# A change to a kernel

A Trainium2 kernel in raw Bass. Each change is traced through the code before it is run; then its result is given, and at the end why.

## The inputs

From the reference program:

~~~python
D_MODEL = 2048
BATCH = 1
SEQ = 256
DEPTH = 1
HEAD_DIM = 128
N_HEADS_DSA = 8
N_HEADS_MOBA = 8
KV_LATENT = 256
IDX_HEADS = 16
IDX_DIM = 64
DSA_TOPK_MAX = 256
MOBA_BLOCK = 256
MOBA_TOPK_MAX = 3
N_MEM = 256
N_HEADS_MEM = 4
D_FF = -(-8 * D_MODEL // (3 * 256)) * 256
ATTN_Q_BLOCK = 128
MOBA_Q_BLOCK = 64
DSA_WIDTH = N_HEADS_DSA * HEAD_DIM
MOBA_WIDTH = N_HEADS_MOBA * HEAD_DIM
MEM_WIDTH = N_HEADS_MEM * HEAD_DIM
SPLIT_SIZES = (DSA_WIDTH, KV_LATENT, IDX_HEADS * IDX_DIM, IDX_DIM, IDX_HEADS,
               MOBA_WIDTH, MOBA_WIDTH, MOBA_WIDTH, D_MODEL, D_MODEL)
IN_WIDTH = sum(SPLIT_SIZES)
ALPHA = (2.0 * DEPTH) ** 0.25
BETA = (8.0 * DEPTH) ** -0.25
LN_EPS = 1e-5
CHUNK = 64
Q_BLOCK = 128
N_HEADS = 4
BRANCH_W = N_HEADS * HEAD_DIM
N_BRANCH = 3
LEFT_CHUNKS = 8
BAND = (LEFT_CHUNKS + 1) * CHUNK
MAX_REL = 128
N_REL = 2 * MAX_REL + 1
QKVG_COLS = N_BRANCH * 4 * BRANCH_W
IN_COLS = QKVG_COLS + N_HEADS + N_BRANCH * D_MODEL
EPS = 1e-6
NEG = -1e30
def setup_inputs(seed=0):
    out = dict(first_inputs(seed))
    for name, value in second_inputs(seed + 1).items():
        if name != "x":
            out[name + "_2"] = value
    return out
def setup_inputs(seed=0):
    import zlib
    import numpy as np
    out = dict(_drawn_inputs(seed))
    spreads = {}
    factors = {'b_gate': 8.0,
     'kv_norm_g': 8.0,
     'idx_k_norm_g': 8.0,
     'idx_k_norm_b': 8.0,
     'norm_g_2': 7.067,
     'b_f_2': 64.0,
     'b_gate_2': 8.0,
     'qk_norm_g_2': 8.0}
    for name, (base, spread) in spreads.items():
        noise = np.random.default_rng([zlib.crc32(name.encode()), seed]).standard_normal(out[name].shape)
        drawn = base * np.exp(spread * noise) if base else spread * noise
        out[name] = __import__('jax').numpy.asarray(drawn.astype(out[name].dtype))
    for name, factor in factors.items():
        out[name] = (out[name] * factor).astype(out[name].dtype)
    return out
~~~

## The kernel

This version passes the check below. Parts that the changes do not touch are left out, as marked.

~~~python
from contextlib import ExitStack, contextmanager
import concourse.bass as bass
from concourse import mybir
F32 = mybir.dt.float32
F32R = mybir.dt.float32r
ACT = mybir.ActivationFunctionType
ALU = mybir.AluOpType
AX = mybir.AxisListType
ds = bass.ds
P = 128
S = 256
R = S // P
D = 2048
KT = D // P
HD = 128
NB = 512
GK = 2
SLOTS = 4
# ... lines 19 to 21 left out
LAT, IDX_H, IDX_D = 256, 16, 64
# ... lines 23 to 37 left out
C_QIDX = C_LAT + LAT
# ... lines 39 to 45 left out
KIDX_W = IDX_D + IDX_H
FIRST_W = LAT + KIDX_W
# ... lines 48 to 62 left out
FED_X = ({5: 0, 6: 1}, {j: j + 2 for j in range(6)})
# ... lines 64 to 69 left out
class Counts:
    def __init__(self, engine, per):
        self.engine, self.per, self.local, self.loop_at = engine, per, {}, None
        self.base = {name: 1 for names in TOKENS.values() for name in names}
    def value(self, name, back=0):
        fixed = self.base.get(name, 0) + self.local.get(name, 0) - back
        if self.loop_at is None:
            return fixed
        i, key = self.loop_at
        step = self.per.get((key, name), 0)
        assert fixed > 0 or step == 0 or self.per.get("counting"), (key, name, fixed)
        return fixed + i * step if step else fixed
    def next(self, name, n=1):
        self.local[name] = self.local.get(name, 0) + n
        return self.value(name)
    def mark(self, mark, name):
        self.per[("mark", mark)] = self.value(name)
    def at(self, mark):
        return self.per.get(("mark", mark), 1)
# ... lines 89 to 104 left out
def slot_of(g):
    k = g - (G_B2 - 4)
    if not 0 <= k < 2 * (SLOTS + MORE):
        return g % SLOTS, SLOTS
    k %= SLOTS + MORE
    return (SLOTS + k if k < MORE else (G_B2 - 4 + k - MORE) % SLOTS), SLOTS + MORE
def some(value):
    return not isinstance(value, int) or value > 0
def two_blocks(nc, a, out, per):
    ctx = ExitStack()
    with ctx:
        def sb(name, shape, dt=F32):
            return ctx.enter_context(nc.sbuf_tensor("b_" + name, shape, dt))
        sems = {}
        def sem(name):
            if name not in sems:
                sems[name] = ctx.enter_context(nc.semaphore("s_" + name))
            return sems[name]
# ... lines 123 to 130 stand in the diff
        ones = sb("ones", [P, P])
        causal = sb("causal", [P, CW])
# ... lines 133 to 164 left out
        def shared(*shapes):
            with ExitStack() as own:
                return [own.enter_context(nc.sbuf_tensor("b_" + n, s, t)) for n, s, t in shapes]
# ... lines 168 to 192 left out
        (qkm_t, vm, qi_t, qd_t, oh, ol, gate_a) = shared(
            ("qkm_t", [P, 2 * H_MOBA, S], F32), ("vm", [P, R, H_MOBA * HD], F32),
            ("qi_t", [P, IDX_H // 2, S], F32), ("qd_t", [P, H_DSA, S], F32),
            ("oh", [P, H_DSA, S], F32R), ("ol", [P, H_DSA, S], F32R), ("gate_a", [P, R, D], F32))
        (_, _, v_dsa) = shared(
            ("pad1", [P, 2 * H_MOBA, S], F32), ("pad2", [P, R, H_MOBA * HD], F32),
# ... lines 199 to 206 stand in the diff
        (ff_h, ff_l) = shared(("ff_h", [P, 4 * 4, S], F32R), ("ff_l", [P, 4 * 4, S], F32R))
        (_, more_stage, more_hi, more_lo) = shared(
            ("pad_more", [P, 32 * S], F32), ("more_stage", [P, MORE, GK, NB], F32),
            ("more_hi", [P, MORE, GK, NB], F32R), ("more_lo", [P, MORE, GK, NB], F32R))
        (q2_t, k2_t, v2, s2_t, y_h, y_l, gate2, merged2) = shared(
            ("q2_t", [P, H_B2, S], F32), ("k2_t", [P, H_B2, S], F32), ("v2", [P, R, BR_W], F32),
# ... lines 213 to 218 stand in the diff
        MEM_SC, MEM_PT = (SC, AUX, PT, OT), (TP, TP + 1, SC, AUX)
        mem_exp = (logits[:, 0, :], logits[:, 1, :], nat[:, 0, :], nat[:, 1, :])
        mem_pt = (probs_t[:, :], aux_a[:, :], aux_b[:, :], silu_g[:, 0, :])
        mem_out = [ps[:, bank, 0:S] for bank in (PT, OT, TP, TP + 1)]
        def bank_of(t, normed):
# ... lines 224 to 229 stand in the diff
            return x.rearrange("p a n -> p (a n)")
        def width(g):
            return FIRST_W if isinstance(g, int) and 1 <= g // (KT // GK) < 2 else NB
        def landing(slot):
            return stage[:, slot] if slot < SLOTS else more_stage[:, slot - SLOTS]
        def upper(slot):
            return w_hi[:, slot] if slot < SLOTS else more_hi[:, slot - SLOTS]
        def rest(slot):
            return w_lo[:, slot] if slot < SLOTS else more_lo[:, slot - SLOTS]
        @block.sync
        def _(sp):
            c = Counts("sp", per)
            def group(w, row, col, n=NB):
                slot, ring = slot_of(c.local.get("g", 0) + c.base.get("g", 0))
                back = c.value("g", ring - 1)
                if some(back):
                    sp.wait_ge(sem("lo_done"), back)
                for at, width_, to in ((col, n, 0),) if n == NB else ((C_LAT, LAT, 0), (C_KIDX, KIDX_W, LAT)):
                    src = w[row:row + GK * P, ds(at, width_)].rearrange("(t p) n -> p t n", p=P)
                    sp.dma_start(landing(slot)[:, :, to:to + width_], src).then_inc(sem(f"landed{slot}"), 16)
                c.next("g")
# ... lines 251 to 256 left out
            def x_chunk(n):
                cols = slice(n * NB, (n + 1) * NB)
# ... lines 259 to 277 left out
            for b in range(H_DSA * HD // NB):
                slot = c.value("g") % SLOTS
                sp.wait_ge(sem("lo_done"), c.value("g", SLOTS - 1))
                src = a["w_uv"][b * 4 * LAT:(b + 1) * 4 * LAT, :].rearrange("(h t p) d -> t p h d", p=P, t=GK)
# ... lines 282 to 322 left out
        def _(pool):
# ... lines 324 to 369 left out
            load(row[:, side:side + 2 * MAX_REL + 1], a["rel_bias"], "ext")
            pool.wait_ge(sem("ext"), 16)
            for edge, at in ((row[:, 0:side], side), (row[:, side + 2 * MAX_REL + 1:], side + 2 * MAX_REL)):
# ... lines 373 to 379 stand in the diff
            load(w_uk_st[:, :], a["w_uk"][0:HD, :], "uk")
            with c.loop(pool, "qk_m", 3) as i:
                pool.wait_ge(sem("idx_done"), c.next("idx_done", 4))
                pool.tensor_copy(qi_st[:, :, :], qi_t[:, ds(i * 2 + 2, 2), :]).then_inc(sem("qi_staged"), 1)
# ... lines 384 to 386 left out
            pool.wait_ge(sem("tile_out0"), c.at("v_dsa"))
            pool.wait_ge(sem("tile_out1"), c.at("v_dsa"))
# ... lines 389 to 393 left out
            def stage_heads(name, n, q_src, v_src):
                with c.loop(pool, name, n) as i:
                    pool.wait_ge(sem("s_done"), i + c.at(name + "s"))
                    pool.tensor_copy(q_st[:, :], flat(q_src[:, ds(i, 1), :])).then_inc(sem("q_staged"), 1)
                    pool.wait_ge(sem("o_done"), i + c.at(name + "o"))
                    pool.tensor_copy(v_st[:, :, :], v_src[:, :, ds(i * HD, HD)]).then_inc(sem("v_staged"), 1)
            def merge(name, merged, gate, tiles):
                with c.loop(pool, name, D // NB) as i:
                    cols = ds(i * NB, NB)
                    for r in range(R):
                        pool.wait_ge(sem(f"tile_out{r}"), i + tiles + 1)
# ... lines 405 to 410 stand in the diff
            merge("merge_b", gate_a, gate_b, c.at("ups_b"))
            c.mark("summed1", "summed")
            pool.wait_ge(sem("tile_out1"), c.at("merged"))
            load(vec_a[:, :], rows(a["ln_g"][0, :]), "vec")
            load(vec_b[:, :], rows(a["ln_b"][0, :]), "vec")
            pool.wait_ge(sem("tp_free"), c.at("fed"))
# ... lines 417 to 442 left out
            def weigh(n, r):
                cols = slice(n * NB, (n + 1) * NB)
# ... lines 445 to 448 left out
            for m in range(3):
# ... lines 450 to 459 left out
                else:
                    if m == 1:
                        for g in range(G_FFN, G_FFN + 2):
                            slot, _ = slot_of(g)
                            pool.wait_ge(sem("hi"), g + 1)
                            pool.wait_ge(sem("lo_done"), g)
                            pool.tensor_tensor(rest(slot), landing(slot), upper(slot).bitcast(F32), ALU.subtract)\
                                .then_inc(sem("lo_done"), 1)
# ... lines 468 to 475 left out
                        pool.wait_ge(sem("lo_done"), G_FFN + 3)
# ... lines 477 to 482 left out
                    pool.wait_ge(sem("tp_done"), c.at(f"turned{m}"))
# ... lines 484 to 492 left out
                elif m == 1:
                    for n in range(4):
                        dst, src = ((vec_a, a["ln_g"]), (vec_b, a["ln_b"]))[n // 2]
                        cols = slice(n % 2 * D // 2, (n % 2 + 1) * D // 2)
# ... lines 497 to 499 left out
            pool.wait_ge(sem("ext"), 32)
            for n in range(3):
                pool.wait_ge(sem("tp_free"), c.at(f"q2_{n}"))
                pool.wait_ge(sem("tile_out1"), c.at(f"v2_{n}"))
                stage_heads(f"branch{n}", H_B2, q2_t if n < 2 else k2_t, v2)
                if n < 2:
                    pool.wait_ge(sem("tile_out1"), c.at(f"gates2_{n}"))
                    load(vec_a[:, :], rows(a["b_gate_2"][0, (n + 1) * D:(n + 2) * D]), "vec")
                if n == 0:
                    pool.wait_ge(sem("s_read"), c.at("forget"))
                    pool.wait_ge(sem("tile_out1"), c.at("ups0") + 4)
                    for h in range(H_B2):
                        for lo, hi in TILE_COLS:
                            src = bass.AP(tensor=ext.tensor, offset=ext.offset + h * (2 * S - 1) + P,
# ... lines 514 to 516 left out
                else:
                    merge(f"merge{n}", merged2, gate2, c.at(f"ups{n}"))
                    c.mark(f"summed_b{n}", "summed")
        @block.tensor
# ... lines 521 to 538 stand in the diff
                for r in range(R):
                    half_group(slot, r, kt, first, last, hi, lo, n)
                c.next("g")
            def half_group(slot, r, kt, first, last, hi, lo, n=NB):
# ... lines 543 to 549 left out
                if r == 1:
                    ins.then_inc(sem("w_used"), 1)
                elif last:
                    ins.then_inc(sem("tile0_done"), 1)
            def by_halves(n, kt, first, last, hi, lo, ready=None):
                slots = [slot_of(c.value("g") + i)[0] for i in range(n)]
                for r in range(R):
                    for i in range(n):
                        if ready:
                            ready(r, i)
                        if r == 0:
                            pe.wait_ge(sem("lo_done"), c.next("lo_done"))
                        half_group(slots[i], r, kt + i * GK, first and i == 0, last and i == n - 1, hi, lo)
                c.next("g", n)
            def weights(kts=KT, hi=x_hi, lo=x_lo, n=NB, hook=None, before=None, rows_last=0):
                groups = kts // GK
                for j in range(groups):
                    if before:
                        before(j)
# ... lines 569 to 582 stand in the diff
                    ready(r)
                    for j in range(4):
                        ins = T(ps[:, TP + j // 2, (j % 2) * S + r * P:(j % 2) * S + (r + 1) * P],
                                nat[:, r, j * P:(j + 1) * P], ident[:, :])
                        if r == 1 and j % 2:
                            ins.then_inc(sem("tp_done"), 1)
                c.next("tp_free", 2)
            def left(r):
                pe.wait_ge(sem(f"tile_out{r}"), c.value(f"tile_out{r}"))
# ... lines 592 to 594 left out
            def feed_batch(src, t):
                for kk in range(2):
                    for r in range(R):
                        ins = T(ps[:, TP + t % 2, kk * S + r * P:kk * S + (r + 1) * P],
                                src[:, r, (2 * t + kk) * P:(2 * t + kk + 1) * P], ident[:, :])
                ins.then_inc(sem("tp_done"), 1)
                c.next("tp_free")
# ... lines 602 to 616 stand in the diff
                def after(j):
# ... lines 618 to 626 stand in the diff
                        pe.wait_ge(sem("chunk"), t + 1)
                    elif t in (4, 6):
                        pe.wait_ge(sem("late_chunk"), t // 2 - 1)
                return by_chunk
            def feed_normed(m, hook=None):
                fed = c.value("tp_free")
                pe.wait_ge(sem("tp_free"), fed)
# ... lines 634 to 643 left out
                            turn_rows(t, r).then_inc(sem("tp_done"), 1)
# ... lines 645 to 650 left out
                                ins.then_inc(sem("tp_done"), 1)
                            c.next("tp_free", 2)
                        keep_warm(LN_FILL[2 * r + 1])
                    pe.wait_ge(sem("tp_free"), fed + 2 * r + i + 1)
                by_halves(2, 0, True, False, x_hi, x_lo, ready=rows_ready)
                for j in range(2, KT // GK):
                    pe.wait_ge(sem("tp_free"), fed + 4 + j - 1)
# ... lines 658 to 684 left out
            def outputs():
# ... lines 686 to 688 left out
                weigh(OT, 0, v_st[:, 0, :], v_st[:, 1, :]).then_inc(sem("o_done"), 1)
# ... lines 690 to 692 left out
            pe.wait_ge(sem("ident"), 1)
            def x_landed(t):
# ... lines 695 to 708 stand in the diff
                pe.wait_ge(sem("tp_free"), c.value("tp_free"))
                pe.wait_ge(sem("nat_ready"), c.next("nat_ready", 2))
                for r in range(R):
                    T(ps[:, TP, r * P:(r + 1) * P], kidx2[:, r, :], ident[:, :])
                T(ps[:, TP, S:S + P], kidx2[:, 0, :], ident[:, :]).then_inc(sem("tp_done"), 1)
# ... lines 714 to 717 left out
                ins.then_inc(sem("tp_done"), 1)
                c.next("tp_free", 2)
            def index_pair(j):
                if j not in (0, 4):
# ... lines 722 to 727 stand in the diff
                    for t, (lo, hi) in enumerate(TILE_COLS):
                        ins = mm(ps[:, bank, lo:hi], qi_st[half, j // 4, t * P:(t + 1) * P],
# ... lines 730 to 743 stand in the diff
                weights(kts=GK, hi=lat_hi, lo=lat_lo)
            with c.loop(pe, "dsa", 4) as i:
# ... lines 746 to 774 left out
            def last_head_at(group_):
                def before(j):
                    if j == group_:
                        pe.wait_ge(sem("o_free"), c.value("o_free"))
# ... lines 779 to 801 left out
                pe.wait_ge(sem("tp_free"), c.value("tp_free", 0 if t == 0 else 1))
# ... lines 803 to 806 left out
                def hook(j):
                    if j in batches:
                        t = batches[j]
                        merged_by(mark, t // 2)
                        feed_one(src, t)
                return hook
            def fed_by(batches):
                def before(j):
                    issued = KT // 2 - len([q for q in batches if q >= j])
                    pe.wait_ge(sem("tp_free"), c.value("tp_free", issued - j - 1))
# ... lines 817 to 823 left out
                def hook(j):
                    if j in batches:
                        if batches[j] == 0:
                            pe.wait_ge(sem("mem"), 16)
                        feed_one(mem_nat, batches[j])
# ... lines 829 to 831 left out
            x_fed = c.value("tp_free")
            chunk_of = first_normed()
            def feed_x(batches):
                def hook(j):
# ... lines 836 to 846 stand in the diff
                             kmem_t[:, h, :], start=True, stop=True)
                ins.then_inc(sem("s_done"), 1)
                c.next("s_read")
            def mem_turn(h):
                pe.wait_ge(sem("p_ready"), c.next("p_ready"))
                for kt in range(2):
                    for r in range(R):
                        ins = T(ps[:, MEM_PT[h], kt * S + r * P:kt * S + (r + 1) * P],
# ... lines 855 to 864 stand in the diff
                    mem_scores(1)
                elif j == 3:
                    mem_scores(2)
                    mem_scores(3)
                elif j == 5:
                    mem_turn(0)
                    mem_turn(1)
                elif j == 6:
# ... lines 873 to 879 stand in the diff
                    if kt == 0:
                        pe.wait_ge(sem("pt_ready"), c.next("pt_ready"))
                    ins = mm(mem_out[h], vmem[:, kt, h * HD:(h + 1) * HD],
# ... lines 883 to 905 left out
                        pe.wait_ge(sem("tp_free"), c.value("tp_free"))
# ... lines 907 to 960 left out
                pe.wait_ge(sem("tp_free"), c.value("tp_free"))
# ... lines 962 to 1001 left out
        def _(act):
            c = Counts("act", per)
            def split():
# ... lines 1005 to 1007 left out
                slot, ring = slot_of(c.base.get("hi", 0) + c.local.get("hi", 0))
# ... lines 1009 to 1012 left out
                    act.wait_ge(sem("w_used"), used)
                n = width(g)
                act.activation(upper(slot)[:, :, 0:n], landing(slot)[:, :, 0:n], ACT.Copy)\
                   .then_inc(sem("hi"), 1)
                c.next("hi")
            def weights(kts=KT, hook=None, more=()):
                groups = kts // GK
                for j in range(groups):
                    for _ in range(1 if groups == 1 else 2 if j == 0 else 0 if j == groups - 1 else 1 + (j in more)):
                        split()
                    c.next("w_used")
                    if hook:
                        hook(j)
            def tile_done(r):
                if r == 0:
                    act.wait_ge(sem("tile0_done"), c.next("tile0_done"))
                else:
                    act.wait_ge(sem("w_used"), c.value("w_used"))
            def evac(dst, func=ACT.Copy, nat_free=True, scale=None):
                for r in range(R):
                    tile_done(r)
                    if r == 0 and nat_free:
                        act.wait_ge(sem("tp_done"), c.value("tp_done"))
                    by = 1.0 if scale is None else scale[:, r:r + 1]
                    act.activation(dst(r), ps[:, ACC + r, :], func, scale=by).then_inc(sem(f"tile_out{r}"), 1)
# ... lines 1038 to 1043 stand in the diff
                    c.next(f"tile_out{r}")
            def hi_batch(dst, t, scale=None):
                act.wait_ge(sem("tp_done"), c.next("tp_done"))
# ... lines 1047 to 1056 left out
            def hi_rows(t, r, scale=None):
                act.wait_ge(sem("tp_done"), c.next("tp_done"))
                rows = slice(r * P, (r + 1) * P)
                dst = x_hi[:, 2 * t:2 * t + 2, rows]
                src = ps[:, TP + t, :].rearrange("p (k s) -> p k s", k=2)[:, :, rows]
# ... lines 1062 to 1088 left out
                    act.wait_ge(sem("tp_done"), c.next("tp_done"))
# ... lines 1090 to 1118 left out
            def probs_out(used):
                act.wait_ge(sem("t_done"), c.next("t_done"))
                act.wait_ge(sem(used), c.value(used))
                act.activation(probs_t[:, 0:CW], ps[:, PT, 0:CW], ACT.Copy).then_inc(sem("pt_ready"), 1)
            def out_hi(dst):
                act.wait_ge(sem("o_done"), c.next("o_done"))
                act.activation(dst, ps[:, OT, 0:S], ACT.Copy).then_inc(sem("oh_done"), 1)
            src = a["w_in"][0:GK * P, C_QIDX:C_QIDX + NB].rearrange("(t p) n -> p t n", p=P)
            act.dma_start(stage[:, 0, :, :], src).then_inc(sem("landed0"), 16)
# ... lines 1128 to 1130 left out
            for t in range(KT // 2):
                hi_batch(x_hi[:, 2 * t:2 * t + 2, :], t)
                if t > 0:
                    split()
# ... lines 1135 to 1155 stand in the diff
                            act.wait_ge(sem("idx_done"), c.next("idx_done"))
                            if c.value("relu_used", 1) > 0:
                                act.wait_ge(sem("relu_used"), c.value("relu_used", 1))
# ... lines 1159 to 1166 stand in the diff
                        act.activation(lat_hi, lat_t[:, :, :], ACT.Copy).then_inc(sem("lat_hi"), 1)
                weights(hook=latent_hi)
# ... lines 1169 to 1174 left out
            with c.loop(act, "dsa", 4) as i:
                def aux_out(dst, used):
                    act.wait_ge(sem("x_done"), c.next("x_done"))
                    act.wait_ge(sem(used), c.value(used))
                    act.activation(dst[:, :], ps[:, AUX, :], ACT.Copy).then_inc(sem("x_ready"), 1)
# ... lines 1180 to 1216 left out
                def hook(j):
                    if j in batches:
                        t = batches[j]
                        hi_batch(x_hi[:, 2 * t:2 * t + 2, :], t)
# ... lines 1221 to 1232 left out
            def feed_into(dst, batches):
                def hook(j):
                    if j in batches:
                        t = batches[j]
                        hi_batch(dst[:, 2 * t:2 * t + 2, :], t)
                return hook
            for b in range(2):
                weights(hook=feed_into(mem_hi, FED_MEM[b]))
                skip_block()
            def k_hook(j):
                if j == 0:
# ... lines 1244 to 1257 stand in the diff
                    ins = act.activation(mem_exp[h][:, r * S:(r + 1) * S],
# ... lines 1259 to 1262 left out
            def mem_probs(h):
                act.wait_ge(sem("t_done"), c.next("t_done"))
                act.activation(mem_pt[h], ps[:, MEM_PT[h], :], ACT.Copy).then_inc(sem("pt_ready"), 1)
            def mem_upper(h):
                act.wait_ge(sem("o_done"), c.next("o_done"))
                act.activation(om_h[:, h, :], mem_out[h], ACT.Copy).then_inc(sem("oh_done"), 1)
            def mem_heads(j):
# ... lines 1270 to 1410 left out
        def _(dve):
            c = Counts("dve", per)
            def split():
# ... lines 1414 to 1416 left out
                slot, _ = slot_of(c.base.get("lo_done", 0) + c.local.get("lo_done", 0))
                dve.wait_ge(sem("hi"), c.next("hi"))
                n = width(g)
                dve.tensor_tensor(rest(slot)[:, :, 0:n], landing(slot)[:, :, 0:n],
                                  upper(slot)[:, :, 0:n].bitcast(F32), ALU.subtract).then_inc(sem("lo_done"), 1)
                c.next("lo_done")
            def weights(kts=KT, hook=None, more=()):
                groups = kts // GK
                for j in range(groups):
                    for _ in range(1 if groups == 1 else 2 if j == 0 else 0 if j == groups - 1 else 1 + (j in more)):
                        split()
                    c.next("w_used")
                    if hook:
                        hook(j)
            def tile_done(r):
                if r == 0:
                    dve.wait_ge(sem("tile0_done"), c.next("tile0_done"))
                else:
                    dve.wait_ge(sem("w_used"), c.value("w_used"))
            def skip_block():
# ... lines 1437 to 1442 stand in the diff
                    src = ps[:, TP + t, :].rearrange("p (k s) -> p k s", k=2)
                    if scale is None:
                        ins = dve.tensor_copy(dst(t), src)
                    else:
                        ins = dve.tensor_scalar(dst(t), src, scale, None, ALU.mult)
                    ins.then_inc(sem("tp_free"), 1)
                    c.next("tp_free")
# ... lines 1450 to 1460 left out
                ins.then_inc(sem("tp_free"), 1)
# ... lines 1462 to 1466 left out
            def lo_rows(t, r, scale=None):
# ... lines 1468 to 1470 left out
                src = ps[:, TP + t, :].rearrange("p (k s) -> p k s", k=2)[:, :, rows]
# ... lines 1472 to 1478 left out
                ins.then_inc(sem("tp_free"), 1)
# ... lines 1480 to 1524 left out
            def gated_at(gate, merged, cols, add):
                dve.wait_ge(sem("gate_ready"), c.next("gate_ready"))
                for r in range(R):
                    tile_done(r)
                    dst = gate if add else merged
# ... lines 1530 to 1560 left out
            def rows_normed(r, vecs):
# ... lines 1562 to 1574 left out
                for h in range(2):
                    cols = slice(h * NB // 2, (h + 1) * NB // 2)
# ... lines 1577 to 1583 left out
                    .then_inc(sem("tp_free"), 1)
# ... lines 1585 to 1605 left out
                    dve.wait_ge(sem("lo_done"), G_FFN + 2)
# ... lines 1607 to 1616 left out
            def norm_root(vecs):
# ... lines 1618 to 1627 left out
                rescale(slice(0, NB // 2)).then_inc(sem("chunk"), 1)
            def norm_chunk(n):
                cols = slice(NB // 2, NB) if n == 0 else slice(NB, 2 * NB)
                centre(cols)
                rescale(cols).then_inc(sem("chunk"), 1)
            for name in TOKENS["dve"]:
                dve.nop().then_inc(sem(name), 1)
            for t in range(KT // 2):
# ... lines 1636 to 1649 stand in the diff
                dve.tensor_copy(kidx2[:, r, 0:IDX_D], ps[:, ACC + r, LAT:LAT + IDX_D])
                dve.tensor_scalar(w_idx[:, r, :], ps[:, ACC + r, LAT + IDX_D:FIRST_W],
# ... lines 1652 to 1654 left out
            def var_of(x, n, mean, eps):
                dve.tensor_scalar(sd[:, 0:n], x, mean, eps, ALU.mult, ALU.add).then_inc(sem("var"), 1)
# ... lines 1657 to 1705 left out
            def index_pair(b, j):
# ... lines 1707 to 1718 left out
            def keys_and_latent():
                dve.wait_ge(sem("tp_done"), c.next("tp_done"))
                dve.tensor_copy(kidx_t[:, :], ps[:, TP, 0:S]).then_inc(sem("tp_free"), 1)
                dve.wait_ge(sem("tp_done"), c.next("tp_done"))
                dve.tensor_copy(lat_t[:, :, :], ps[:, TP + 1, :].rearrange("p (k s) -> p k s", k=2))\
                   .then_inc(sem("tp_free"), 1)
# ... lines 1725 to 1734 stand in the diff
                        keys_and_latent()
                    if b >= 4:
                        if j == 0 and b == 4:
# ... lines 1738 to 1744 stand in the diff
                    dve.max(best8[:, :], score[:, lo:hi]).then_inc(sem("dve_step"), 1)
# ... lines 1746 to 1749 left out
            dve.tensor_tensor(score[:, :], score[:, :], causal[:, :], ALU.add).then_inc(sem("dve_step"), 1)
# ... lines 1751 to 1758 stand in the diff
                           .then_inc(sem("lat_lo"), 1)
                    take8(b, 1)
# ... lines 1761 to 1768 left out
            dve.tensor_tensor(bias_d[:, :], bias_m[:, :], score[:, :], ALU.add).then_inc(sem("dve_step"), 1)
# ... lines 1770 to 1811 left out
                def hook(j):
                    if j in batches:
                        t = batches[j]
                        lo_batch(x_hi[:, 2 * t:2 * t + 2, :], x_lo[:, 2 * t:2 * t + 2, :], t)
# ... lines 1816 to 1826 left out
            def feed_into(hi, lo, batches):
                def hook(j):
                    if j in batches:
                        t = batches[j]
                        lo_batch(hi[:, 2 * t:2 * t + 2, :], lo[:, 2 * t:2 * t + 2, :], t)
                return hook
# ... lines 1833 to 1835 left out
            def norm_in(j):
# ... lines 1837 to 1840 left out
                elif j == 2:
                    centre(slice(NB, 2 * NB))
                elif j == 3:
# ... lines 1844 to 1856 stand in the diff
                dve.tensor_reduce(mem_max[:, h, :], src, AX.X, ALU.max).then_inc(sem("dve_step"), 1)
# ... lines 1858 to 1869 left out
            def mem_rest(h):
                dve.wait_ge(sem("oh_done"), c.next("oh_done"))
                c.next("o_done")
# ... lines 1873 to 1881 stand in the diff
                    mem_norm(0)
# ... lines 1883 to 1909 left out
                        dve.wait_ge(sem("tp_done"), c.value("tp_done"))
# ... lines 1911 to 2142 left out
~~~

## The check

Each version is built for the chip and then run in the instruction-level simulator with its race detector on. The run must end, and the outputs must be finite and agree with the reference within bounds. A version can fail by a data race, a semaphore race, a deadlock, NaN or inf, wrong values, a read of memory that it has not written, or a refusal by the build. The simulator fills memory that was never written with NaN and refuses most reads of bytes that still belong to an earlier tile.

## Change 1, to the kernel above

~~~diff
--- before.py
+++ after.py
@@ -123,8 +123,8 @@
         stage = sb("stage", [P, SLOTS, GK, NB])
         w_hi = sb("w_hi", [P, SLOTS, GK, NB], F32R)
         w_lo = sb("w_lo", [P, SLOTS, GK, NB], F32R)
-        x_hi = sb("x_hi", [P, KT, S], F32R)
-        x_lo = sb("x_lo", [P, KT, S], F32R)
+        x_hl = sb("x_hl", [P, KT, 2, S], F32R)
+        x_hi, x_lo = x_hl[:, :, 0, :], x_hl[:, :, 1, :]
         vec_a = sb("vec_a", [P, D])
         vec_b = sb("vec_b", [P, D])
         ident = sb("ident", [P, P])
@@ -199,8 +199,8 @@
             ("v_dsa", [P, R, H_DSA * HD], F32))
         (_, gate_b) = shared(("pad", [P, 3 * 8 * S], F32), ("gate_b", [P, R, D], F32))
         x_res = sb("x_res", [P, R, D])
-        (mem_nat, mem_hi, mem_lo, kmem_t, vmem) = shared(
-            ("mem_nat", [P, R, D], F32), ("mem_hi", [P, KT, S], F32R), ("mem_lo", [P, KT, S], F32R),
+        (mem_nat, mem_hl, kmem_t, vmem) = shared(
+            ("mem_nat", [P, R, D], F32), ("mem_hl", [P, KT, 2, S], F32R),
             ("kmem_t", [P, H_MEM, S], F32), ("vmem", [P, R, H_MEM * HD], F32))
         (qmem_t, om_h, om_l) = shared(
             ("qmem_t", [P, H_MEM, S], F32), ("om_h", [P, H_MEM, S], F32R), ("om_l", [P, H_MEM, S], F32R))
@@ -213,6 +213,7 @@
             ("s2_t", [P, H_B2, S], F32), ("y_h", [P, H_B2, S], F32R), ("y_l", [P, H_B2, S], F32R),
             ("gate2", [P, R, D], F32), ("merged2", [P, R, D], F32))
         lat_hi, lat_lo = oh[:, 0:2, :], ol[:, 0:2, :]
+        mem_hi, mem_lo = mem_hl[:, :, 0, :], mem_hl[:, :, 1, :]
         x_in = gate_a
         ps = ctx.enter_context(nc.psum_tensor("b_ps", [P, 8, NB], F32))
         ACC, TP, SC, AUX, PT, OT = 0, 2, 4, 5, 6, 7
@@ -224,6 +225,9 @@
             return (SC, PT)[t - 2] if normed and t in (2, 3) else TP + t % 2
         def columns(t):
             return [slice(2 * t + k - 4, 2 * t + k - 3) for k in range(2)]
+        HEADS_IN = ((ACC, ACC + 1, SC, AUX), (TP, TP + 1, SC, AUX), (ACC, ACC + 1, PT, OT), (TP, TP + 1, SC, AUX),
+                    (ACC, ACC + 1, PT, SC), (TP, TP + 1, ACC, ACC + 1), (PT, SC, TP, TP + 1), (ACC, ACC + 1, PT, SC))
+        KEYS_MEM, QUERIES_MEM = (SC, AUX, PT, OT), (ACC, ACC + 1, SC, AUX)
         ext = nc.dram_tensor("rel_ext", [H_B2, 2 * S - 1], F32).ap()
         block = ctx.enter_context(nc.Block())
         def flat(x):
@@ -373,7 +377,7 @@
                 pool.tensor_copy(edge, row[:, at:at + 1].to_broadcast([H_B2, side])).then_inc(sem("pool_step"), 1)
                 pool.wait_ge(sem("pool_step"), c.next("pool_step"))
             load(ext, row, "ext")
-            pool.wait_ge(sem("tp_free"), c.at("q_idx"))
+            pool.wait_ge(sem("heads_out"), c.at("q_idx"))
             pool.tensor_copy(qi_st[:, :, :], qi_t[:, 0:2, :]).then_inc(sem("qi_staged"), 1)
             load(vec_a[:, :], rows(a["b_gate"][0, :]), "vec")
             load(vec_b[:, :], rows(a["b_gate"][1, :]), "vec")
@@ -405,6 +409,7 @@
                         ins = pool.tensor_tensor(merged[:, r, cols], merged[:, r, cols], gate[:, r, cols], ALU.add)
                     ins.then_inc(sem("summed"), 1)
                     c.next("summed")
+            pool.wait_ge(sem("heads_out"), c.at("qk_m"))
             stage_heads("moba", H_MOBA, qkm_t[:, 0:H_MOBA, :], vm)
             pool.wait_ge(sem("s_done"), H_MOBA + c.at("mobas"))
             load(x_res[:, :, :], a["x"].rearrange("(r p) n -> p r n", p=P), "x_res")
@@ -521,18 +526,6 @@
         def _(pe):
             c = Counts("pe", per)
             mm, T = nc.tensor.matmul, nc.tensor.transpose
-            def first_group():
-                order = ((x_hi, w_hi), (x_lo, w_hi), (x_hi, w_lo))
-                pe.wait_ge(sem("hi"), 1)
-                for k, (x, w) in enumerate(order):
-                    if k == 2:
-                        pe.wait_ge(sem("lo_done"), c.next("lo_done"))
-                    for r in range(R):
-                        for t in range(GK):
-                            ins = mm(ps[:, ACC + r, :], x[:, t, r * P:(r + 1) * P], w[:, 0, t, :],
-                                     start=k == 0 and t == 0, stop=False)
-                ins.then_inc(sem("w_used"), 1)
-                c.next("g")
             def group(kt, first, last, hi, lo, n=NB):
                 slot, _ = slot_of(c.base.get("g", 0) + c.local.get("g", 0))
                 pe.wait_ge(sem("lo_done"), c.next("lo_done"))
@@ -569,14 +562,46 @@
                     if rows_last and j == groups - rows_last:
                         by_halves(rows_last, j * GK, j == 0, True, hi, lo)
                         break
-                    if isinstance(c.value("g"), int) and c.value("g") == 0:
-                        first_group()
-                    else:
-                        group(j * GK, j == 0, j == groups - 1, hi, lo, n)
+                    group(j * GK, j == 0, j == groups - 1, hi, lo, n)
                     if hook:
                         hook(j)
                 for r in range(R):
                     c.next(f"tile_out{r}")
+            def heads_block(banks, hl, hook=None, before=None):
+                others = c.value("heads_out")
+                for j in range(KT // GK):
+                    if before:
+                        before(j)
+                    slot, _ = slot_of(c.value("g"))
+                    last = j == KT // GK - 1
+                    by_part = c.value("g") == 0
+                    if by_part:
+                        pe.wait_ge(sem("hi"), 1)
+                    else:
+                        pe.wait_ge(sem("lo_done"), c.next("lo_done"))
+                    for n, bank in enumerate(banks):
+                        if j == 0 and others:
+                            pe.wait_ge(sem("heads_out"), max(1, others - 4 + n))
+                        cols = slice(n * P, (n + 1) * P)
+                        for t in range(GK):
+                            mm(ps[:, bank, :], upper(slot)[:, t, cols], flat(hl[:, j * GK + t, :, :]),
+                               start=j == 0 and t == 0, stop=False)
+                            if not by_part:
+                                ins = mm(ps[:, bank, 0:S], rest(slot)[:, t, cols], hl[:, j * GK + t, 0, :],
+                                         start=False, stop=last and t == GK - 1)
+                        if last and n < 3:
+                            ins.then_inc(sem("heads_done"), 1)
+                    if by_part:
+                        pe.wait_ge(sem("lo_done"), c.next("lo_done"))
+                        for n, bank in enumerate(banks):
+                            for t in range(GK):
+                                ins = mm(ps[:, bank, 0:S], rest(slot)[:, t, n * P:(n + 1) * P],
+                                         hl[:, j * GK + t, 0, :], start=False, stop=False)
+                    ins.then_inc(sem("w_used"), 1)
+                    c.next("g")
+                    if hook:
+                        hook(j)
+                c.next("heads_out", 4)
             def turn(ready):
                 pe.wait_ge(sem("tp_free"), c.value("tp_free"))
                 for r in range(R):
@@ -602,15 +627,12 @@
             def keep_warm(n):
                 for _ in range(n):
                     T(ps[:, OT, 0:P], ident[:, :], ident[:, :])
-            def feed_weights(src, ready, **how):
+            def feed_first(src, ready, warm):
                 pe.wait_ge(sem("tp_free"), c.value("tp_free"))
                 for t in range(2):
                     ready(t)
                     feed_batch(src, t)
-                last = how.pop("hook", None)
-                warm = how.pop("warm", None)
-                if warm:
-                    warm()
+                warm()
                 def before(j):
                     issued = min(j + 2, KT // 2)
                     pe.wait_ge(sem("tp_free"), c.value("tp_free", issued - j - 1))
@@ -618,9 +640,7 @@
                     if j + 2 < KT // 2:
                         ready(j + 2)
                         feed_batch(src, j + 2)
-                    if last:
-                        last(j)
-                weights(before=before, hook=after, **how)
+                heads_block(HEADS_IN[0], x_hl, before=before, hook=after)
             def first_normed():
                 def by_chunk(t):
                     if t < 3:
@@ -695,14 +715,12 @@
                 if t % 2 == 0:
                     pe.wait_ge(sem(f"x_in{t // 2}"), 16)
             keep_warm(15)
-            feed_weights(x_in, x_landed, warm=lambda: keep_warm(6))
-            def turn_first(then=None):
-                def hook(j):
+            feed_first(x_in, x_landed, warm=lambda: keep_warm(6))
+            def banks_left(n):
+                def before(j):
                     if j == 0:
-                        turn(left)
-                    if then:
-                        then(j)
-                return hook
+                        pe.wait_ge(sem("heads_out"), c.value("heads_out", n))
+                return before
             def keys_and_latent(j):
                 if j != 2:
                     return
@@ -722,6 +740,7 @@
                     return
                 if j == 0:
                     pe.wait_ge(sem("qi_staged"), c.next("qi_staged"))
+                    pe.wait_ge(sem("heads_out"), 16)
                 pe.wait_ge(sem("idx_read"), c.value("idx_read"))
                 for n, bank in enumerate((AUX, OT)):
                     half = slice(n * IDX_D, (n + 1) * IDX_D)
@@ -730,14 +749,21 @@
                                  kidx_t[half, 0:hi - lo], start=True, stop=True)
                     ins.then_inc(sem("idx_done"), 1)
                     c.next("idx_read")
-            weights(n=FIRST_W, hook=turn_first())
+            def latent_read(j):
+                if j == 0:
+                    for r in range(R):
+                        left(r)
+            weights(n=FIRST_W, before=banks_left(2))
+            pe.wait_ge(sem("tp_free"), c.value("tp_free"))
+            heads_block(HEADS_IN[1], x_hl, before=banks_left(0))
+            heads_block(HEADS_IN[2], x_hl, before=latent_read, hook=keys_and_latent)
+            pe.wait_ge(sem("tp_free"), c.value("tp_free"))
+            heads_block(HEADS_IN[3], x_hl)
+            for b in range(4):
+                heads_block(HEADS_IN[4 + b], x_hl, hook=index_pair)
+            weights(before=banks_left(2))
             weights()
-            weights(hook=turn_first(keys_and_latent))
-            weights(hook=turn_first())
-            for b in range(4):
-                weights(hook=turn_first(index_pair))
-            weights(hook=turn_first())
-            weights()
+            pe.wait_ge(sem("heads_out"), c.value("heads_out"))
             pe.wait_ge(sem("idx_read"), c.value("idx_read"))
             pe.wait_ge(sem("lat_lo"), 1)
             for b in range(H_DSA * HD // NB):
@@ -836,11 +862,14 @@
                     if j in batches:
                         chunk_of(batches[j])
                         feed_one(x_res, batches[j])
-                    elif batches is FED_X[1] and j == 6:
-                        turn(left)
                 return hook
-            weights(hi=mem_hi, lo=mem_lo, hook=feed_x(FED_X[0]))
-            weights(before=lambda j: pe.wait_ge(sem("tp_free"), x_fed + j + 1), hook=feed_x(FED_X[1]))
+            def queries_ready(j):
+                if j == 0:
+                    for r in range(R):
+                        left(r)
+                pe.wait_ge(sem("tp_free"), x_fed + j + 1)
+            heads_block(KEYS_MEM, mem_hl, hook=feed_x(FED_X[0]))
+            heads_block(QUERIES_MEM, x_hl, before=queries_ready, hook=feed_x(FED_X[1]))
             def mem_scores(h):
                 for r in range(R):
                     ins = mm(ps[:, MEM_SC[h], r * S:(r + 1) * S], qmem_t[:, h, r * P:(r + 1) * P],
@@ -855,10 +884,9 @@
                                 mem_exp[h][:, r * S + kt * P:r * S + (kt + 1) * P], ident[:, :])
                 ins.then_inc(sem("t_done"), 1)
             def mem_heads(j):
-                if j == 0:
-                    turn(left)
-                elif j == 2:
+                if j == 2:
                     pe.wait_ge(sem("tp_free"), c.value("tp_free"))
+                    pe.wait_ge(sem("heads_out"), c.value("heads_out"))
                     pe.wait_ge(sem("s_read"), c.value("s_read"))
                     pe.wait_ge(sem("o_free"), c.value("o_free"))
                     mem_scores(0)
@@ -873,7 +901,7 @@
                     pe.wait_ge(sem("s_read"), c.value("s_read"))
                     mem_turn(2)
                     mem_turn(3)
-            weights(hi=mem_hi, lo=mem_lo, hook=mem_heads)
+            weights(hi=mem_hi, lo=mem_lo, before=banks_left(2), hook=mem_heads)
             for kt in range(2):
                 pe.wait_ge(sem(f"tile_out{kt}"), c.value(f"tile_out{kt}"))
                 for h in range(H_MEM):
@@ -1038,6 +1066,16 @@
                     c.next(f"tile_out{r}")
             def to_nat(func=ACT.Copy, scale=None):
                 evac(lambda r: nat[:, r, :], func, scale=scale)
+            def heads_rest(banks, dst):
+                for n, bank in enumerate(banks):
+                    if n < 3:
+                        act.wait_ge(sem("heads_done"), c.next("heads_done"))
+                    else:
+                        act.wait_ge(sem("w_used"), c.value("w_used"))
+                    act.activation(dst[:, n, :], ps[:, bank, S:2 * S], ACT.Copy).then_inc(sem("heads_rest"), 1)
+            def heads_of(b):
+                dst, at = (qi_t, b) if b < 2 else (qd_t, b - 2) if b < 4 else (qkm_t, b - 4)
+                heads_rest(HEADS_IN[b], dst[:, at * 4:at * 4 + 4, :])
             def skip_block():
                 c.next("tile0_done")
                 for r in range(R):
@@ -1135,21 +1173,20 @@
                 c.next("w_used")
             for _ in range(AHEAD):
                 split()
-            to_nat()
+            act.wait_ge(sem("ext"), 32)
+            heads_of(0)
             weights()
             skip_block()
-            c.next("tp_done", 2)
             def small_roots(j):
                 if j in (3, 5):
                     root(sd[:, 0:R])
             weights(hook=small_roots)
-            to_nat()
-            c.next("tp_done", 2 + 2)
+            heads_of(1)
+            c.next("tp_done", 2)
             for b in range(2):
                 weights()
-                to_nat()
-                c.next("tp_done", 2)
-            for _ in range(4):
+                heads_of(b + 2)
+            for b in range(4):
                 def index_pair(j):
                     if j in (0, 4):
                         for dst, bank in ((relu_s[:, :], AUX), (aux_b[:, 0:CW], OT)):
@@ -1159,8 +1196,7 @@
                             act.activation(dst, ps[:, bank, 0:CW], ACT.Relu).then_inc(sem("idx_read"), 1)
                             c.next("relu_used")
                 weights(hook=index_pair)
-                to_nat()
-                c.next("tp_done", 2)
+                heads_of(b + 4)
             for b in range(2):
                 def latent_hi(j):
                     if b == 0 and j == 0:
@@ -1244,14 +1280,9 @@
                     root(sd[:, 0:R])
                 feed_into(x_hi, FED_X[0])(j)
             weights(hook=k_hook)
-            to_nat()
-            def q_hook(j):
-                feed_into(x_hi, FED_X[1])(j)
-                if j == 6:
-                    c.next("tp_done", 2)
-            weights(hook=q_hook)
-            to_nat()
-            c.next("tp_done", 2)
+            heads_rest(KEYS_MEM, kmem_t)
+            weights(hook=feed_into(x_hi, FED_X[1]))
+            heads_rest(QUERIES_MEM, qmem_t)
             def mem_exps(h):
                 act.wait_ge(sem("nmax"), c.next("nmax"))
                 for r in range(R):
@@ -1437,6 +1468,12 @@
                 c.next("tile0_done")
                 for r in range(R):
                     c.next(f"tile_out{r}")
+            def heads_out(banks, dst):
+                for n, bank in enumerate(banks):
+                    dve.wait_ge(sem("heads_rest"), c.next("heads_rest"))
+                    dve.tensor_tensor(dst[:, n, :], dst[:, n, :], ps[:, bank, 0:S], ALU.add)\
+                       .then_inc(sem("heads_out"), 1)
+                    c.next("heads_out")
             def heads_in(dst, scale=None):
                 for t in range(2):
                     dve.wait_ge(sem("tp_done"), c.next("tp_done"))
@@ -1636,14 +1673,14 @@
                 lo_batch(x_hi[:, 2 * t:2 * t + 2, :], x_lo[:, 2 * t:2 * t + 2, :], t)
                 split()
                 c.next("w_used")
-            skip_block()
             for _ in range(AHEAD):
                 split()
             dve.wait_ge(sem("ext"), 32)
             def heads_of(b):
-                dst, b = (qi_t, b) if b < 2 else (qd_t, b - 2) if b < 4 else (qkm_t, b - 4)
-                heads_in(lambda t: dst[:, b * 4 + 2 * t:b * 4 + 2 * t + 2, :])
-            weights(hook=lambda j: heads_of(0) if j == 0 else None)
+                dst, at = (qi_t, b) if b < 2 else (qd_t, b - 2) if b < 4 else (qkm_t, b - 4)
+                heads_out(HEADS_IN[b], dst[:, at * 4:at * 4 + 4, :])
+            heads_of(0)
+            weights()
             for r in range(R):
                 tile_done(r)
                 dve.tensor_copy(lat_nat[:, r, :], ps[:, ACC + r, 0:LAT])
@@ -1725,10 +1762,6 @@
                 c.next("tp_free", 2)
             for b in range(1, 8):
                 def q_hook(j):
-                    if b > 1 and j == 0:
-                        heads_of(b - 1)
-                        if b == 2:
-                            c.mark("q_idx", "tp_free")
                     if b == 1:
                         small_norms(j)
                     if b == 2 and j == 2:
@@ -1738,7 +1771,10 @@
                             dve.wait_ge(sem("const"), 1)
                         index_pair(b - 4, j)
                 weights(hook=q_hook)
-                skip_block()
+                heads_of(b)
+                if b == 1:
+                    c.mark("q_idx", "heads_out")
+            c.mark("qk_m", "heads_out")
             def take8(t, rounds):
                 lo, hi = TILE_COLS[t]
                 for _ in range(rounds):
@@ -1751,8 +1787,6 @@
             dve.wait_ge(sem("dve_step"), c.next("dve_step"))
             for b in range(2):
                 def hook(j):
-                    if b == 0 and j == 0:
-                        heads_of(7)
                     if b == 0 and j == 1:
                         dve.wait_ge(sem("lat_hi"), 1)
                         dve.tensor_tensor(lat_lo, lat_t[:, :, :], lat_hi.bitcast(F32), ALU.subtract)\
@@ -1844,13 +1878,9 @@
                     rescale(slice(NB, 2 * NB)).then_inc(sem("chunk"), 1)
                 feed_into(x_hi, x_lo, FED_X[0])(j)
             weights(hook=norm_in)
-            skip_block()
-            def keys_in(j):
-                feed_into(x_hi, x_lo, FED_X[1])(j)
-                if j == 6:
-                    heads_in(lambda t: kmem_t[:, 2 * t:2 * t + 2, :])
-            weights(hook=keys_in)
-            skip_block()
+            heads_out(KEYS_MEM, kmem_t)
+            weights(hook=feed_into(x_hi, x_lo, FED_X[1]))
+            heads_out(QUERIES_MEM, qmem_t)
             def mem_maxima(h):
                 dve.wait_ge(sem("s_done"), c.next("s_done"))
                 src = ps[:, MEM_SC[h], :].rearrange("p (r k) -> p r k", r=R)
@@ -1873,9 +1903,7 @@
                 dve.tensor_tensor(om_l[:, h, :], mem_out[h], om_h[:, h, :].bitcast(F32), ALU.subtract)\
                    .then_inc(sem("o_free"), 1)
             def mem_heads(j):
-                if j == 0:
-                    heads_in(lambda t: qmem_t[:, 2 * t:2 * t + 2, :])
-                elif j == 2:
+                if j == 2:
                     mem_maxima(0)
                     mem_maxima(1)
                 elif j == 3:
~~~

### Trace

1. The hunks in order.
- x_hi/x_lo become strided views of x_hl [P, KT, 2, S]; mem_hi/mem_lo likewise of mem_hl.
- HEADS_IN, KEYS_MEM and QUERIES_MEM name four PSUM banks per block (ACC=0,1; TP=2,3; SC=4; AUX=5; PT=6; OT=7).
- Pool: the qi_st copy waits heads_out at mark q_idx; moba staging waits heads_out at mark qk_m.
- PE: first_group goes; heads_block is added, weights stationary, x_hl moving, N=512. feed_weights becomes feed_first; turn_first becomes banks_left and latent_read; the mem blocks change likewise.
- ACT: heads_rest copies columns S:2S of each bank into dst and increments heads_rest. to_nat calls and tp_done skips go.
- DVE: heads_out adds columns 0:S into dst and increments heads_out. heads_in calls go.

2. Operands. flat(hl[:, kt, :, :]) on [P,2,S] is "p a n -> p (a n)", 512 contiguous F32R elements. Output ps[:, bank, :] is 512 fp32, one bank. Stationary upper(slot)[:, t, cols] is [128,128]. `rest(slot)` with `hl[:, ., 0, :]` writes columns 0:S. Columns 0:S collect W_hi·x_hi + W_lo·x_hi and S:2S collects W_hi·x_lo; the sum is the same three products as before. Head layout: out[col, s], one head per bank, equals the former transposed nat. For qi, 128 columns hold two 64-wide heads, the old layout again. DVE reads one PSUM and one SBUF input; legal.

3. Accumulation flags. In bank n the start is set at j=0, t=0 on the full bank; the next matmul to 0:S uses start=False. One group per bank, so no second start clears it. The stop lies only on the last 0:S matmul; the Trainium skill's PSUM page says last_mm has no hardware effect. No matmul over columns S:2S carries a stop of its own, and the skill does not make that an error.

4. heads_done. At j=7, n=0,1,2 increment heads_done on the bank's last matmul; n=3 increments w_used. Matmuls complete in order, so ACT reads banks 0..2 after heads_done, bank 3 after w_used. ACT's weights() has advanced w_used through j=7 by then. Does ACT's bank read meet PE in the same bank? Each bank is finished when signalled; PE works on later banks. DVE reads after heads_rest, so ACT and DVE do not meet in one bank either: ACT is one bank ahead.

5. Reuse waits: `if j == 0 and others: wait heads_out >= max(1, others-4+n)`. The base: is heads_out in TOKENS? Counts.base holds 1 for names in TOKENS; the TOKENS lines are left out and unchanged, so heads_out is absent and starts at 0. After block 0 others=4; heads_out's final value after b blocks is 4b.

6. Bank conflicts block by block.
- Block 0: (0,1,4,5). keep_warm uses OT; feeds use TP, TP+1.
- Latent block follows in ACC 0,1: before=banks_left(2) waits heads_out >= c.value("heads_out",2)=4-2=2. Banks 0 and 1 have been read. Good.
- Block 1: (2,3,4,5), others=4. PE waits tp_free (all feeds read), banks_left(0) waits 4. Good.
- Block 2: (0,1,6,7), others=8. latent_read waits tile_out0/1 at j=0; ACT's skip_block and DVE's copies supply tile_out for the latent tile. n waits 4,5,6,7: block 0 complete. The hook keys_and_latent at j=2 transposes into TP, TP+1, which block 1 used. Are those read by then? Block 2's j=0 waits went up to max(1, 8-4+3)=7: block 1's outputs 5,6,7, which are banks 2,3,4. TP and TP+1 outputs are heads_out 5 and 6. Closed.

7. Block 3: (2,3,4,5), others=12. PE waits tp_free for kidx and latent. Waits at n: 8,9,10,11. Banks 2,3,4,5 by block 1 gave outputs 5..8; n=0 at 8 covers all. Good.
- Block 4: (0,1,6,4), others=16, waits 12,13,14,15. Banks 0,1,6 from block 2 gave outputs 9,10,11; 12 covers them. Bank 4 (SC) from block 3 is its third output, 15; n=3 waits 15. Good. The hook index_pair writes AUX, OT: `if j == 0: wait heads_out 16`; block 3's AUX output is 16, block 2's OT is 12. Good.
- Block 5: (2,3,0,1), others=20, waits 16..19. Banks 2,3: block 3 outputs 13,14. Banks 0,1: block 4 outputs 17,18; n=2 waits 18. n=2 targets bank 0 (17), n=3 waits 19 for bank 1 (18). Good.
- Block 6: (6,4,2,3), others=24, waits 20..23. Banks 6 and 4: outputs 19,20; n=0 waits 20. Banks 2,3: outputs 21,22, waits 22,23. Good.
- Block 7: (0,1,6,4), others=28, waits 24..27. Banks 0,1: outputs 23,24; covered at 24. Bank 6: 25, wait 26. Bank 4: 26, wait 27. Good.
- weights(before=banks_left(2)): c.value = 32-2=30; block 7 outputs 29,30 are banks 0,1. Good. After it comes a wait at 32.

8. Could PE and the consumers deadlock? In blocks 4 to 7 DVE runs index_pair inside weights, then heads_of(b). PE's next block waits at n for the previous block's first outputs 21.. only after n=1. Question: block 5's wait for 18 needs DVE to finish heads_of(4)'s second head, which follows DVE's weights hooks of block 4. DVE's split in block 5 is after heads_of(4), but AHEAD groups are already split; PE's j=0 needs lo_done for its first group, which was split ahead (2 at j=0, none at the last). DVE's weights(j=0) splits two without a wait on w_used; the hook waits on idx_read, which ACT raises after its wait on idx_done, produced by PE at its hook j. index_pair(0) on PE in block 4 needs qi_staged: the pool copy after heads_out at q_idx, marked after b=1, which is 8. No cycle.

9. The pool loop qk_m: `pool.wait_ge(idx_done)` then copies qi_t[:, 2i+2 ..]. With i=0..2 this reaches qi_t up to index 7, heads_of(1), finished at 8. Closed by the q_idx wait at 8. The moba wait at 32 covers qkm_t for the pool. For qd_t (blocks 2, 3) PE in dsa reads after the wait `heads_out >= c.value` = 32. Good.

10. First writes to qi_t: does ACT's earlier write alias live bytes? shared() gives overlapping bytes: gate_a/x_in, oh, ol stand after qd_t in the same stack, so they are separate. v_dsa sits after pad1 and pad2, over qi_t and on: pads are qkm_t and vm sizes, so v_dsa [P,R,1024] (8 KiB) lies over qi_t. Its write was formerly after the q blocks, and index pairs read only qi_st. "act.wait_ge(ext, 32)" stands before heads_of(0), while rel_ext row data may alias. The pool's row wait is the same one DVE already had.

11. ext at 32 on ACT and DVE: pool raises ext by 16 twice, before the heads_out wait, so no cycle arises on the printed lines. ACT waits ext only after its splits.

12. DVE write order in lo_rows/mem: mem_hl has the same bytes as mem_hi+mem_lo, and mem_nat precedes it, so kmem_t and vmem keep their offsets. x_hl is equally sized. No partial alias changes, but are x_hi/x_lo elsewhere used through flat or other reshapes? `x_hi[:, 2*t:2*t+2, rows]` slices work on the view. 13. mem_hl interleaves hi and lo, so batch t covers 16K+4K·t of the region, the same span 16K to 48K as before; ACT and DVE both write after tp_done from PE's feed of mem_nat, which waits "mem". Whether the gate_b reads at 24K to 40K precede batch 0, which lies at 32K once x_res's 16K is counted, rests on left-out lines; formerly batch 0's hi already wrote at 32K.

14. kmem_t at 48K to 52K past x_res, that is 64K to 68K, lies over gate_a. ACT now writes it after heads_done of the KEYS block, which follows PE's reads of gate_a in order. qmem_t at 0 to 4K lies over mem_nat, whose feeds precede KEYS. Closed.

15. KEYS_MEM writes SC, AUX, PT, OT before the s_read and o_free waits in mem_heads. Were those banks read by then? OT: last_head_at waits o_free inside an earlier projection. SC and PT: the last head's output matmul needs its pt_ready, which follows the score reads. QUERIES (0,1,4,5), others=36: n=2 waits 34 and SC is output 33; n=3 waits 35 and AUX is 34; banks 0,1 wait left(r). The value block's banks_left(2) waits 38, covering banks 0,1. mem_scores waits 40.

16. heads blocks advance neither tile0_done nor tile_out on any engine, and the matching skip_block and to_nat calls are gone. In this part, tp_done on ACT skips only the two keys_and_latent turns, which DVE consumes. Consistent.

17. No fault is found. The riskiest new access is KEYS_MEM's start into OT and PT, closed by the o_free wait in last_head_at, whose call sites are partly left out. The forecast is a pass.

Verdict before the run: it passes the check (chance of passing: 77 in 100).

### Result

The version passed the check. It also gave the right result on a Trainium2 chip.

## Why change 1 passed

A near version failed with a data race:

~~~text
PsumBankConflict: PSUM bank conflict (core 0): PE WRITE(b_ps) and the earlier Activation READ(b_ps) both use PSUM bank 4, partitions 0-31, and nothing orders them: the earlier instruction is Activation instruction #68 and engine PE is only synchronized with Activation instructions through #67.
Prior Instruction I-11010 : ACT Activation wait:S[s_heads_done]>=12 out=[dt.float32@b_qd_t_set+1536:[[2048, 128], [1, 256]]] in=[dt.float32@b_ps_set+2304:[[4096, 128], [1, 256]], 0, 1, 0] func=ActivationFunctionType.Copy  update:S[s_heads_rest]++1
[cut]
~~~

From that version to this one:

~~~diff
--- before.py
+++ after.py
@@ -581,8 +581,6 @@
                         pe.wait_ge(sem("lo_done"), c.next("lo_done"))
                     for n, bank in enumerate(banks):
-                        if j == 0 and n == 0 and others > 4:
-                            pe.wait_ge(sem("heads_out"), others - 4)
-                        if j == 0 and n == 2 and others > 2:
-                            pe.wait_ge(sem("heads_out"), others - 2)
+                        if j == 0 and others:
+                            pe.wait_ge(sem("heads_out"), max(1, others - 4 + n))
                         cols = slice(n * P, (n + 1) * P)
                         for t in range(GK):
~~~

The easiest place to break is block 4 of the eight heads blocks. `HEADS_IN[3]` is `(TP, TP + 1, SC, AUX)` and `HEADS_IN[4]` is `(ACC, ACC + 1, PT, SC)`, so bank 4 (SC) moves from place n=2 to n=3. Block 3's four additions bring `heads_out` to 13, 14, 15 and 16; SC is the 15th. Block 4 starts with `others` = 16.

The near version waited for 12 at n=0 and for 14 at n=2, with no wait at n=3. So PE could write SC knowing only that TP and TP+1 had been read. Its message names that pair: an Activation read of `b_ps_set+2304`, which is 4·512+256, the right half of bank 4, into `b_qd_t_set+1536`, head 6, after `s_heads_done` reached 12, which is block 3's n=2. PE was synchronized only through Activation #67, likely the n=1 read.

This version waits `max(1, others - 4 + n)` at every n. At n=3 that is 15, and DVE's 15th `heads_out` follows its wait on `heads_rest`, which the Activation read of SC increments. Both readers of the bank are therefore ordered. The rule, that two engines may not access one PSUM bank and quadrant at once, is on the Trainium skill's PSUM page and matches the message.

The trace in hindsight. The forecast was right. Step 7 decided it: it counted block 4's SC as block 3's third output, 15, met by the wait of 15 at n=3, which is exactly where the near version broke. These statements are false. Step 6 has "ACT's skip_block" help to supply `tile_out`, but its printed lines only advance counts and signal nothing. Step 8: "the previous block's first outputs 21.. only after n=1"; for block 6, `others` is 24 and n=1 itself waits for 24-4+1 = 21. Step 15 asks about four banks but argues only for OT, SC and PT, so AUX is left open there. Steps 13 and 15 rest partly on left-out lines, and step 5 infers that `heads_out` has no token. The pass settles these for the simulated run, the open gate_b order included.

To carry over. When successive blocks take PSUM banks in different orders and one counter frees them, work out for each place n the count at which its own bank was last read, and check that the wait before that place reaches it.
